# A change to a kernel

A Trainium2 kernel in raw Bass. Each change is traced through the code before it is run; then its result is given, and at the end why.

## The inputs

From the reference program:

~~~python
D_MODEL = 1024
BATCH = 1
SEQ = 1024
DEPTH = 2
N_A_LAYERS = DEPTH // 2
N_B_LAYERS = DEPTH - N_A_LAYERS
M_HEADS = 4
M_V_DIM = D_MODEL // M_HEADS
M_QK_DIM = M_V_DIM // 2
M_CHUNK = 128
GATE_CAP = 15.0
M_IN_DIM = 2 * M_HEADS * M_QK_DIM + 2 * D_MODEL + 2 * M_HEADS
A_HEADS = 16
A_KV_HEADS = 4
A_GROUP = A_HEADS // A_KV_HEADS
A_HEAD_DIM = 64
WINDOW = 128
ROPE_DIM = A_HEAD_DIM // 4
ROPE_THETA = 500000.0
D_FF = 4 * D_MODEL
DEEPNORM_ALPHA = (2 * DEPTH) ** 0.25
DEEPNORM_BETA = (8 * DEPTH) ** -0.25
LN_EPS = 1e-5
RMS_EPS = 1e-6
N_MOD = 6
kernel_name = "yoco_mlstm_swa_sink_hybrid"
F32 = jnp.float32
_drawn_inputs = setup_inputs
def setup_inputs(seed: int = 0) -> dict:
    key = jax.random.key(seed)
    ks = jax.random.split(key, 24)
    nrm = jax.random.normal
    D = D_MODEL
    kv_dim = A_KV_HEADS * A_HEAD_DIM
    x = nrm(ks[0], (BATCH, SEQ, D), F32)
    c = nrm(ks[1], (BATCH, D), F32)
    offsets = jax.random.randint(ks[2], (BATCH, 1), 0, 1024, dtype=jnp.int32)
    positions = offsets + jnp.arange(SEQ, dtype=jnp.int32)[None, :]
    ada_w = nrm(ks[3], (DEPTH, D, N_MOD * D), F32) * (0.1 * D ** -0.5)
    ada_b = nrm(ks[4], (DEPTH, N_MOD * D), F32) * 0.01
    kv_ada_w = nrm(ks[5], (D, 2 * D), F32) * (0.1 * D ** -0.5)
    kv_ada_b = nrm(ks[6], (2 * D,), F32) * 0.01
    a_w_in = nrm(ks[7], (N_A_LAYERS, D, M_IN_DIM), F32) * D ** -0.5
    b_i = nrm(ks[8], (N_A_LAYERS, M_HEADS), F32) * 0.01
    b_f = jnp.linspace(3.0, 6.0, M_HEADS, dtype=F32)[None, :] + nrm(ks[9], (N_A_LAYERS, M_HEADS), F32) * 0.01
    a_b_gates = jnp.concatenate([b_i, b_f], axis=-1)
    a_norm_w = 1.0 + 0.02 * nrm(ks[10], (N_A_LAYERS, D), F32)
    a_w_out = nrm(ks[11], (N_A_LAYERS, D, D), F32) * (D ** -0.5 * DEEPNORM_BETA)
    w_k = nrm(ks[12], (D, kv_dim), F32) * D ** -0.5
    w_v = nrm(ks[13], (D, kv_dim), F32) * (D ** -0.5 * DEEPNORM_BETA)
    w_kv = jnp.concatenate([w_k, w_v], axis=-1)
    b_w_q = nrm(ks[14], (N_B_LAYERS, D, A_HEADS * A_HEAD_DIM), F32) * D ** -0.5
    b_sinks = nrm(ks[15], (N_B_LAYERS, A_HEADS), F32) * 0.5
    b_w_o = nrm(ks[16], (N_B_LAYERS, A_HEADS * A_HEAD_DIM, D), F32) * ((A_HEADS * A_HEAD_DIM) ** -0.5 * DEEPNORM_BETA)
    mlp_w_up = nrm(ks[17], (DEPTH, D, D_FF), F32) * D ** -0.5
    mlp_w_down = nrm(ks[18], (DEPTH, D_FF, D), F32) * (D_FF ** -0.5 * DEEPNORM_BETA)
    ln_g = 1.0 + 0.02 * nrm(ks[19], (2 * DEPTH, D), F32)
    ln_b = 0.02 * nrm(ks[20], (2 * DEPTH, D), F32)
    return {"x": x, "c": c, "positions": positions, "ada_w": ada_w, "ada_b": ada_b,
            "kv_ada_w": kv_ada_w, "kv_ada_b": kv_ada_b, "a_w_in": a_w_in, "a_b_gates": a_b_gates,
            "a_norm_w": a_norm_w, "a_w_out": a_w_out, "w_kv": w_kv, "b_w_q": b_w_q,
            "b_sinks": b_sinks, "b_w_o": b_w_o, "mlp_w_up": mlp_w_up, "mlp_w_down": mlp_w_down,
            "ln_g": ln_g, "ln_b": ln_b}
def setup_inputs(seed=0):
    import zlib
    import numpy as np
    out = dict(_drawn_inputs(seed))
    spreads = {}
    factors = {'ada_b': 4.497,
     'kv_ada_w': 4.989,
     'kv_ada_b': 30.505,
     'a_norm_w': 26.567,
     'b_sinks': 38.656}
    for name, (base, spread) in spreads.items():
        noise = np.random.default_rng([zlib.crc32(name.encode()), seed]).standard_normal(out[name].shape)
        drawn = base * np.exp(spread * noise) if base else spread * noise
        out[name] = __import__('jax').numpy.asarray(drawn.astype(out[name].dtype))
    for name, factor in factors.items():
        out[name] = (out[name] * factor).astype(out[name].dtype)
    return out
~~~

## The kernel

This version passes the check below. Parts that the changes do not touch are left out, as marked.

~~~python
import math
from contextlib import ExitStack
import numpy as np
import concourse.bass as bass
from concourse import mybir
F32 = mybir.dt.float32
F32R = mybir.dt.float32r
I32 = mybir.dt.int32
ALU = mybir.AluOpType
ACT = mybir.ActivationFunctionType
P = 128
S = 1024
D = 1024
DFF = 4 * D
T = S // P
K = D // P
HALF = 512
H = 4
DV = D // H
HC = H * T
AH = 16
UNITS = AH // 4 * T
PAIRS = UNITS // 2
# ... lines 24 to 26 left out
RH = ROT // 2
# ... lines 28 to 34 left out
TWO_PI = (6.28125, 1.9350051879882812e-3, 3.0199159819733e-7)
# ... lines 36 to 56 stand in the diff
W_Q = W_KV + 4
# ... lines 58 to 61 left out
RING = 3
def slot_of(w):
    for first in (W_MLP0, W_MLP1):
# ... lines 65 to 72 left out
def former_in_slot(w):
    for first in (W_MLP0, W_MLP1):
# ... lines 75 to 80 left out
    before = [x for x in range(w) if slot_of(x) == slot_of(w)]
# ... lines 82 to 90 left out
QUADRANT = {"P7": (1, 1), "P4": (1, 0), "P2": (0, 0), "P1": (0, 0), "P6": (1, 0), "P5": (1, 1), "P3": (0, 1)}
PLAIN_GROUPS = 8 + 16
UPS = ("P7", "P4", "P2", "P1", "P6", "P5", "P3")
# ... lines 94 to 112 left out
def load_order():
    out = []
    def ada(v, first=0, end=K):
# ... lines 116 to 132 stand in the diff
    w(18, 19)
    ada(G_M0, 0, 3)
    w(20)
    ada(G_M0, 3, 5)
# ... lines 137 to 165 stand in the diff
WEIGHTS_BEFORE = [sum(x[0] == "w" for x in COUNTED[:n]) for n in range(N_STAGE + 1)]
# ... lines 167 to 176 stand in the diff
OPERAND_HIS, W_SUMS, H_SUMS = 14 * len(SEVEN) + 8, 4 * len(SEVEN), 4 * len(SEVEN)
# ... lines 178 to 187 left out
    out, first = "", {}
    def add(name, what):
        nonlocal out
        first[name] = len(out)
# ... lines 192 to 213 left out
ENGINES, FIRST = group_engines()
QUERY_GROUP = {x: FIRST["q"] + n for n, x in enumerate(QUERY)}
ACT_BEFORE = [ENGINES[:g].count("A") for g in range(len(ENGINES) + 1)]
DVE_BEFORE = [ENGINES[:g].count("D") for g in range(len(ENGINES) + 1)]
PASSES = [W_V, W_V + 4, W_O, W_O + 4, W_OUT, W_OUT + 4, W_KV, W_Q, W_Q + 4, W_OP, W_OP + 4]
def early_release(w):
    for n, first in enumerate(PASSES):
# ... lines 221 to 224 left out
    for first, name in ((W_MLP0, "mlp0"), (W_MLP1, "mlp1")):
# ... lines 226 to 234 left out
    for first, names in ((W_OP, ("op0", "op1b")), (W_KV, ("kv", "kv")), (W_OUT, ("out0", "out1b")),
                         (W_O, ("o0", "o1b")), (W_V, ("v", "v"))):
# ... lines 237 to 243 left out
def build(nc, stream, early, xt, x, consts, out):
    ctx = ExitStack()
    def sb(name, shape, dt=F32, where=ctx):
        return where.enter_context(nc.sbuf_tensor(name, shape, dt))
    def sem(name):
        return ctx.enter_context(nc.semaphore(name))
    with ctx:
        resid = sb("resid", [P, T, H * (DV + 1)])
# ... lines 252 to 260 left out
        stage = sb("stage", [P, 2, D])
        with ExitStack() as a:
            spare_r = sb("spare_r", [P, 2, D], F32R, where=a)
        scratch = sb("scratch", [P, 2, HALF])
# ... lines 265 to 288 left out
        with ExitStack() as a:
            rope = sb("rope", [P, T, 2 * ROT], where=a)
            angle = sb("angle", [P, T, RH], where=a)
            turns = sb("turns", [P, T, RH], where=a)
            sinks = sb("sinks", [P, AH], where=a)
            posi = sb("posi", [P, T], I32, where=a)
# ... lines 295 to 307 left out
        lnrows = sb("lnrows", [P, 2, D])
        with ExitStack() as a:
            qk = sb("qk", [P, T, D], where=a)
# ... lines 311 to 330 left out
        ulo_dram = nc.dram_tensor("ulo_dram", (len(UPS), P, 4, HALF), F32, kind="Internal").ap()
        stage_loaded = [sem("stage_loaded0"), sem("stage_loaded1")]
        early_in = [[sem(f"early_in{vec}_{k}") for k in range(K)] for vec in range(2)]
        mod_bias_in = sem("mod_bias_in")
# ... lines 335 to 341 stand in the diff
        early_sum = sem("early_sum")
        loads_used = sem("loads_used")
# ... lines 344 to 346 left out
        group_done = sem("group_done")
# ... lines 348 to 355 left out
        sum_read = sem("sum_read")
# ... lines 357 to 361 left out
        gate_v = sem("gate_v")
        diag_ready = sem("diag_ready")
        d_ready = sem("d_ready")
        rows_out = sem("rows_out")
# ... lines 366 to 372 stand in the diff
        s_ready = sem("s_ready")
# ... lines 374 to 379 left out
        hs_ready = sem("hs_ready")
# ... lines 381 to 387 stand in the diff
        ut_ready = sem("ut_ready")
# ... lines 389 to 404 left out
        w_sums = sem("w_sums")
# ... lines 406 to 412 stand in the diff
        spilled = [sem(f"spilled{t}") for t in range(T)]
# ... lines 414 to 427 left out
        resid_in = sem("resid_in")
# ... lines 429 to 500 left out
        SUM_PLACES = (("P7", (0, 1)), ("P4", (1, 0)), ("P6", (1, 1)), ("P5", (0, 0)))
# ... lines 502 to 515 left out
        def down_bank(first, product, t):
            if product in ("P2", "P7", "P4"):
                return M if t == RING else (first + t) % RING
# ... lines 519 to 524 stand in the diff
        @block.sync
        def _(sp):
            sp.dma_start(cs[:, 0, :], consts["c"]).then_inc(c_in, 16)
            for vec in range(2):
                for k in range(K):
                    sp.dma_start(early_chunk(vec, k),
                                 early[2 * vec + k // 4][:, k % 4 * D:(k % 4 + 1) * D]).then_inc(early_in[vec][k], 16)
            for k in range(K):
                if k < 2:
                    sp.dma_start(stage[:, k, :], stream[k]).then_inc(stage_loaded[k], 16)
                sp.dma_start(resid[:, k, 0:S], xt[k]).then_inc(xt_in[k], 16)
            def load_pairs(start, end, shift):
                with sp.Fori(start // 2, end // 2) as i:
                    for b in range(2):
                        sp.wait_ge(loads_used, 2 * i + (b - 1))
                        sp.dma_start(stage[:, b, :], stream[2 * i + (b + shift)]).then_inc(stage_loaded[b], 16)
            def load_one(n):
# ... lines 542 to 560 stand in the diff
                cut = slice((int(name[2]) - 1) * HALF, int(name[2]) * HALF)
                src = stream.rearrange("(c j) p n -> c j p n", j=2)[row // 2 + 4 * i, :, :, cut]
                sp.dma_start(dst, src.rearrange("j p n -> p j n")).then_inc(landed, 16)
            def down_row(m, name, q, i):
                n = GATE_BASE[m] + 4 * q + CHUNK_ROWS.index(name)
                sp.wait_ge(loads_used, n - 1 + 4 * i)
# ... lines 567 to 579 left out
            def store_sum(m, n):
                sp.wait_ge(u_sum_lo, 4 * m + n + 1)
                dst, parts = ulo_dram[UPS.index(SUM_PLACES[n][0])], sum_parts(n)
# ... lines 583 to 654 left out
        def _(pool):
# ... lines 656 to 662 left out
            def chunk_rows(w, c, dst, landed):
                src = rows_dram[w].rearrange("(h t) n -> t h n", t=T)[c]
                pool.dma_start(dst, src.partition_broadcast(P)).then_inc(landed, 16)
# ... lines 666 to 671 stand in the diff
# ... lines 672 to 684 left out
# ... lines 685 to 691 stand in the diff
            def norm_scale(ln, t):
                j = t % 2
                pool.wait_ge(moments_ready, T * ln + t + 1)
                step.mark(pool.tensor_scalar(rstd[:, j, :], moments[:, j, 1:2], LN_EPS, None, ALU.add))
                step.mark(pool.tensor_tensor(rstd[:, j, :], rstd[:, j, :], neghalf[:, 0:1], ALU.pow))
# ... lines 697 to 705 stand in the diff
                norm_scale(0, t)
            def mlp_sums(m):
# ... lines 708 to 715 left out
                pool.wait_ge(group_done, first + 2)
                pool.dma_start(lnrows[:, 1, :], consts["ln_b"][2 * m].partition_broadcast(P)).then_inc(rows_in, 16)
# ... lines 718 to 723 stand in the diff
            for t in range(T):
                norm_scale(1, t)
            pool.wait_ge(group_done, FIRST["kv"])
            pool.dma_start(mask[:], consts["mask"]).then_inc(att_in, 16)
# ... lines 728 to 739 left out
            for p in range(PAIRS):
# ... lines 741 to 743 left out
# ... lines 744 to 750 stand in the diff
# ... lines 751 to 754 left out
            pool.wait_ge(group_done, both_start(FIRST["mlp1"], CHUNKS - 1) + 10)
# ... lines 756 to 768 left out
        def _(act):
# ... lines 770 to 776 left out
            def split(n, w, i=0, per=0):
# ... lines 778 to 781 left out
                former = former_in_slot(w)
# ... lines 783 to 792 left out
            for k in range(K):
# ... lines 794 to 797 left out
                act.activation(resid[:, k, HALF:S], resid[:, k, HALF:S], ACT.Identity, scale=mulv[:, 0, k:k + 1],
# ... lines 799 to 801 left out
# ... lines 802 to 807 stand in the diff
                    act.activation(qk[:, 4 * half:4 * half + 4, n * P:(n + 1) * P],
# ... lines 809 to 1093 left out
            def mlp_through(m):
                mlp_up(m)
                act.wait_ge(group_done, FIRST[MLP[m]] + 8)
                first = both_start(FIRST[MLP[m]], 1)
                sum_high(m, 0)
                sum_high(m, 1)
                sum_high(m, 2)
                high_in_place(m, 1)
                high_in_place(m, 2)
                sum_high(m, 3)
                both_up_hi(m, first, "P7", 0, 0, -16)
                high_in_place(m, 3)
                with act.Fori(0, len(SEVEN)) as i:
                    both_up(m, first, 0, i)
                both_up(m, both_start(FIRST[MLP[m]], end), len(SEVEN), 0, last=True)
# ... lines 1109 to 1229 left out
        def _(v):
# ... lines 1231 to 1238 left out
            def ada(vec, k):
                total = total_of(vec)
                if k == 0:
                    if vec == G_F1:
# ... lines 1243 to 1260 stand in the diff
                for k in range(first, end):
                    ada(vec, k)
            def take_mod(vec):
                v.wait_ge(sum_done, SUM_NUMBER[vec] + 1)
                dst = mods[:, vec, :]
                v.tensor_tensor(dst, ps[:, SUM_BANK.get(vec, M), 0:K], dst, ALU.add).then_inc(sum_read, 1)
# ... lines 1267 to 1280 left out
            def preps(*blocks):
                for w in blocks:
                    scale(NUMBER["w", w], w)
                    low(NUMBER["w", w], w)
            def preps_and_parts(w):
                preps(w)
                for part in BESIDE_QK[w]:
                    adas(*part)
            def modulation(j, sc, sh, ln=None, inv=1.0):
                v.wait_ge(sum_read, max(SUM_NUMBER.get(x, 0) for x in (sc, sh)) + 1)
                step.mark(v.tensor_scalar(mulv[:, j, :], mods[:, sc, :], 1.0, inv, ALU.add, ALU.mult))
                if ln is None:
                    step.mark(v.tensor_copy(addv[:, j, :], mods[:, sh, :]))
                    return
                step.mark(v.tensor_tensor(addv[:, j, :], mulv[:, j, :], fcols[:, 3 + ln, :], ALU.mult))
                step.mark(v.tensor_tensor(addv[:, j, :], addv[:, j, :], mods[:, sh, :], ALU.add))
                step.mark(v.tensor_tensor(mulv[:, j, :], mulv[:, j, :], fcols[:, ln, :], ALU.mult))
# ... lines 1298 to 1346 left out
            for half in range(2):
                rows = slice(64 * half, 64 * half + 64)
                at = 64 * half
# ... lines 1350 to 1356 stand in the diff
                            gt[:, 0, :].rearrange("p (g t) -> p g t", t=T), ALU.add).then_inc(gate_v, 1)
            v.wait_ge(gate_e, 3)
            v.tensor_scalar(gt[:, 1, :], gt[:, 2, :], CAP, None, ALU.mult).then_inc(gate_v, 1)
            v.wait_ge(gate_e, 4)
            e, e1, rest, log = gt[:, 2, 0:HC], gt[:, 2, HC:2 * HC], gt[:, 3, HC:2 * HC], gt[:, 3, 0:HC]
            v.tensor_scalar(e1, e, 1.0, None, ALU.add).then_inc(gate_v, 1)
# ... lines 1363 to 1396 left out
            v.tensor_scalar(negm[:], row[:, 4, :], -1.0, None, ALU.mult).then_inc(gate_v, 1)
            v.tensor_tensor(row[:, 7, :], row[:, 2, :], row[:, 4, :], ALU.add).then_inc(gate_v, 1)
            preps_and_parts(10)
# ... lines 1400 to 1408 stand in the diff
                v.wait_ge(group_done, g + 1)
                dst = resid[:, t, :].rearrange("p (h n) -> p h n", h=H)[:, 2 * nh:2 * nh + 2, 0:DV]
                v.tensor_copy(dst, ps[:, g % RING, :].rearrange("p (h n) -> p h n", h=2)).then_inc(dve_evac, 1)
            def weigh(c):
# ... lines 1413 to 1419 stand in the diff
                                dmat[:].rearrange("p h n -> p (h n)"), ALU.mult).then_inc(s_ready, 1)
            for tile in range(2 * T):
                nh, t = divmod(tile, T)
# ... lines 1423 to 1433 stand in the diff
                    weigh(0)
            def two_heads(t, pair):
                return qk[:, t, :].rearrange("p (a b n) -> p a b n", a=2, b=2)[:, :, pair, :]
# ... lines 1437 to 1451 left out
            def update(c, h):
                if c == 0:
                    v.wait_ge(state_done, h + 1)
                    v.tensor_copy(cstate[:, h, :], ps[:, M, 0:DV + 1]).then_inc(c_updated, 1)
                elif c < T - 1:
                    v.wait_ge(state_done, H * c + h + 1)
                    v.scalar_tensor_tensor(cstate[:, h, :], cstate[:, h, :],
                                           cols[:, 4, h * T + c:h * T + c + 1],
                                           ps[:, M, 0:DV + 1], ALU.mult, ALU.add).then_inc(c_updated, 1)
            for c in range(T):
                if c + 1 < T:
# ... lines 1463 to 1470 stand in the diff
                ada(G_M0, c)
# ... lines 1472 to 1519 left out
            def make_lo(event, t):
                for j in range(2):
                    v.wait_ge(ut_hi, 2 * (event + t) + j + 1)
                    cut = slice(t * P, (t + 1) * P)
# ... lines 1524 to 1530 stand in the diff
                                          turns[:, 0, :].unsqueeze(1).to_broadcast([P, T, RH]), ALU.mult))
                step.mark(v.tensor_scalar(turns[:], angle[:], 1.0 / (2 * math.pi), ROUNDER, ALU.mult, ALU.add))
                step.mark(v.tensor_scalar(turns[:], turns[:], -ROUNDER, None, ALU.add))
                for part in TWO_PI:
                    step.mark(v.scalar_tensor_tensor(angle[:], turns[:], -part, angle[:], ALU.mult, ALU.add))
                step.mark(v.tensor_scalar(angle[:], angle[:], PI_IN, -PI_IN, ALU.min, ALU.max))
                step.mark(v.tensor_scalar(turns[:], angle[:], math.pi / 2, None, ALU.add))
                wrap = rope[:, :, 0:RH]
                step.mark(v.tensor_scalar(wrap, turns[:], math.pi, -2 * math.pi, ALU.is_gt, ALU.mult))
                step.mark(v.tensor_tensor(turns[:], turns[:], wrap, ALU.add))
                v.tensor_scalar(turns[:], turns[:], PI_IN, -PI_IN, ALU.min, ALU.max).then_inc(angle_ready, 1)
            add_bias(G_M0)
            for t in range(T):
# ... lines 1544 to 1546 left out
                if t == T - 2:
                    preps(26, 27)
                apply_gate(1, t)
                if t >= 1:
# ... lines 1551 to 1556 stand in the diff
            take_u(TR_HS, T - 1, fcols[:, 6, :], None)
            make_lo(TR_HS, T - 1)
            def half_stats(ln, t, half):
                if t >= LAG:
                    v.wait_ge(xhat_ready, T * ln + t - 1)
# ... lines 1562 to 1567 left out
            def add_out(g, t, nh, alpha):
                v.wait_ge(group_done, g + 1)
# ... lines 1570 to 1583 stand in the diff
            for t in range(T):
                g = half_group("out1", t)
# ... lines 1586 to 1599 stand in the diff
# ... lines 1600 to 1655 left out
            def both_chunk(m, first, q, i, last=False):
                def gate(j):
# ... lines 1658 to 1661 left out
                    col = (1, 1, 0, 0)[j]
# ... lines 1663 to 1687 left out
                def add(product, *tiles):
                    for t in tiles:
                        n = 4 * DOWNS.index(product) + t
                        v.wait_ge(group_done, first + 14 + n + 1 + BOTH_GROUPS * i)
                        former = {"P1": "P2", "P6": "P4", "P5": "P7"}.get(product)
# ... lines 1693 to 1701 left out
# ... lines 1702 to 1707 stand in the diff
# ... lines 1708 to 1841 left out
            def mlp_through(m, tail, between=None):
                mlp_chunk(m)
                with v.Fori(0, len(SEVEN)) as i:
                    both_chunk(m, both_start(FIRST[MLP[m]], 1), 0, i)
                both_chunk(m, both_start(FIRST[MLP[m]], CHUNKS - 1), len(SEVEN), 0, last=True)
                if between:
                    between()
                last_downs(m, tail)
# ... lines 1850 to 1868 left out
            def tail_kv(t, nh):
# ... lines 1870 to 1872 left out
                if t == T - 1:
                    preps(98, 99)
                norm(1, t, (1,))
                if t >= LAG:
# ... lines 1877 to 1883 stand in the diff
# ... lines 1884 to 1955 left out
            def totals(n):
                p, cut = n // 2, slice(n % 2 * GROUP, (n % 2 + 1) * GROUP)
                small = att[:, p % 2]
                v.wait_ge(exp_ready, n + 1)
                step.mark(v.tensor_tensor(small[:, 5, cut], small[:, 2, cut], small[:, 4, cut], ALU.add))
                v.reciprocal(small[:, 5, cut], small[:, 5, cut]).then_inc(den_ready, 1)
            def out_lo(p):
# ... lines 1963 to 1965 left out
# ... lines 1966 to 1972 stand in the diff
# ... lines 1973 to 1975 left out
# ... lines 1976 to 1982 stand in the diff
                if t == T - 2:
                    totals(0)
                    totals(1)
                    preps(106, 107)
            for p in range(PAIRS):
                more = p + 1 < PAIRS
# ... lines 1989 to 1995 left out
                for w in LATE.get(p - 1, ()):
# ... lines 1997 to 2007 stand in the diff
                    scale(NUMBER["w", 115], 115)
# ... lines 2009 to 2053 left out
        def _(pe):
# ... lines 2055 to 2058 left out
            def need(w):
                pe.wait_ge(loads_used, NUMBER["w", w] + 1)
            def sum_vector(vec):
# ... lines 2062 to 2069 stand in the diff
                    pe.wait_ge(sum_read, SUM_NUMBER[vec] - (1 if vec in SUM_BANK else 0))
                for k in range(K):
                    last = pe.matmul(ps[:, bank, k:k + 1], total[:, k * P:(k + 1) * P], ones[:, 0:1], start=True,
                                     stop=True)
                last.then_inc(sum_done, 1)
# ... lines 2075 to 2089 left out
            def by_token(g, w0, t, part=(0, 1, 2, 3)):
                for j in part:
# ... lines 2092 to 2097 left out
                    for kk in range(2):
                        k = 2 * j + kk
                        cut, col = slice(t * P, (t + 1) * P), slice(kk * HALF, (kk + 1) * HALF)
# ... lines 2101 to 2151 left out
            def qk_head(n, halves=(0, 1)):
                need(n)
                for half in halves:
# ... lines 2155 to 2158 left out
                    for k in range(K):
                        col = slice(k * P, (k + 1) * P)
# ... lines 2161 to 2185 left out
            row = scratch[0:HC].rearrange("p a (b n) -> p (a b) n", n=P)
            pe.wait_ge(gate_v, 7)
            for j, r in enumerate((2, 4)):
# ... lines 2189 to 2209 stand in the diff
# ... lines 2210 to 2221 left out
            for nh in range(2):
# ... lines 2223 to 2234 stand in the diff
                if n:
# ... lines 2236 to 2253 left out
            for c in range(T):
                if c + 1 < T:
# ... lines 2256 to 2266 stand in the diff
                by_token(FIRST["o0"] + c, W_O, c, part=(2,))
# ... lines 2268 to 2270 left out
            for t in range(T):
# ... lines 2272 to 2277 left out
                if t >= 1:
                    pe.wait_ge(gated, T + t)
                    transpose_tile(TR_HS, t - 1, qk[:, t - 1, :], by_pairs=True)
# ... lines 2281 to 2287 stand in the diff
                    transpose_tile(TR_HS, T - 1, qk[:, T - 1, :], by_pairs=True)
            def normed(event, ln, t):
                pe.wait_ge(xhat_ready, T * ln + t + 1)
# ... lines 2291 to 2300 left out
            def mlp_chunk(m):
                first, w0, event = FIRST[MLP[m]], (W_MLP0, W_MLP1)[m], (TR_LN0, TR_LN2)[m]
                load0 = NUMBER["w", w0 + CHUNK_LOADS[0]]
                for u in range(8):
# ... lines 2305 to 2311 left out
                    for k in range(K):
                        col = slice(k * P, (k + 1) * P)
# ... lines 2314 to 2320 left out
                for d in range(16):
# ... lines 2322 to 2326 left out
                    cut, col = slice(t * P, (t + 1) * P), slice(nh * HALF, (nh + 1) * HALF)
# ... lines 2328 to 2373 left out
            def mlp_through(m, tail=None):
                mlp_chunk(m)
                with pe.Fori(0, len(SEVEN)) as i:
                    both_chunk(m, both_start(FIRST[MLP[m]], 1), 0, i)
                first = both_start(FIRST[MLP[m]], CHUNKS - 1)
                both_chunk(m, first, len(SEVEN), 0, last=True)
                pe.wait_ge(act_evac, ACT_BEFORE[first] + 6)
                pe.wait_ge(w_low, D_LOWS * (m + 1))
                for d in range(16):
                    t, nh = d // 2, d % 2
                    g = first + 14 + d
                    if d in (0, 8):
                        pe.wait_ge(h_low, H_LOWS * m + 7 * len(SEVEN) + (2 if d == 0 else 4))
                    if d >= RING:
                        wait_evac(pe, g)
                    for f in range(4):
                        h = ((H11, H12), (H21, H22))[t // 4][f // 2]
                        w = ((B11, B21), (B12, B22))[nh][f // 2]
                        cut = slice(t % 4 * P, (t % 4 + 1) * P)
                        last_one = product(ps[:, g % RING, :], place_r(LAST_H_HI[h])[:, f % 2, cut],
                                           place_r(h)[:, f % 2, cut], place_r(LAST_D_HI[w])[:, f % 2, :],
                                           place_r(w)[:, f % 2, :], f == 0, f == 3)
                    last_one.then_inc(group_done, 1)
                    if tail and nh == 1 and t >= LAG:
                        if t == LAG:
                            pe.wait_ge(act_evac, ACT_BEFORE[first] + 8)
                        tail(t - LAG)
# ... lines 2401 to 2526 left out
    ada = [f["ada_w"][0].reshape(K, P, 6, D), f["kv_ada_w"].reshape(K, P, 2, D), f["ada_w"][1].reshape(K, P, 6, D)]
# ... lines 2528 to 2548 left out
    stream = np.empty((N_LOADS, P, D), np.float32)
    for n, x in enumerate(ORDER):
        stream[n] = blocks[x[1]] if x[0] == "w" else ada[where[x[1]][0]][x[2], :, where[x[1]][1]]
    early = np.stack([ada[0][4 * half:4 * half + 4, :, which] for which in (1, 0) for half in range(2)])
# ... lines 2553 to 2584 left out
~~~

## The check

Each version is built for the chip and then run in the instruction-level simulator with its race detector on. The run must end, and the outputs must be finite and agree with the reference within bounds. A version can fail by a data race, a semaphore race, a deadlock, NaN or inf, wrong values, a read of memory that it has not written, or a refusal by the build. The simulator fills memory that was never written with NaN and refuses most reads of bytes that still belong to an earlier tile. The race detector takes semaphore waits and drains, with what follows from them, as order. Queue order serves between TensorE's matmuls and transposes, except in the row-tile case below; on another engine it does not order a compute instruction's write after an earlier compute instruction's read, whatever the distance. It also counts as data races, when nothing orders them, two engines on one PSUM bank and 32-partition quadrant, reads included; two matmuls from different row tiles of one tiling mode into one bank and quadrant; and two Pool instructions in which different Q7 cores both read or both write the same 16 partitions, the cores being counted from each operand's start partition. A wait on an engine's compute instruction covers its earlier compute instructions. Most reads of SBUF or PSUM bytes last written under another tensor's name are refused, padding included.

## Change 1, to the kernel above

~~~diff
--- before.py
+++ after.py
@@ -36,21 +36,21 @@
 PI_IN = 3.1415925
 SC_M0, SH_M0, G_M0, SH_F0, SC_F0, G_F0, SH_KV, SC_KV, SH_M1, SC_M1, G_M1, SH_F1, SC_F1, G_F1 = range(14)
 NVEC = 14
-SUMMED = [SC_M0, SH_F0, SC_F0, SH_KV, SC_KV, SH_F1, SH_M1, SC_M1, SC_F1, G_M1, G_F1]
+SUMMED = [SC_M0, SH_F0, SC_F0, SH_KV, SC_KV, SH_M1, SC_M1, G_M1, SH_F1, SC_F1, G_F1]
 SUM_NUMBER = {v: n for n, v in enumerate(SUMMED)}
 SUM_BANK = {v: 6 + n % 2 for n, v in enumerate(SUMMED[1:8])}
-IN_GATE_ROW = (SH_KV, SC_KV, SH_M1, SC_M1, G_M1)
-SIDE = (SH_F1, SC_F1)
-SUMMED_BEFORE = {SC_F0: SH_F0, SH_F1: SC_F0, SC_F1: SH_F1, G_M0: SC_F1, G_F0: G_F1,
-                 SC_KV: SH_KV, SH_M1: SC_KV, SC_M1: SH_M1, G_M1: SC_M1}
-BESIDE_QK = {7: [(SH_F0, 0, 3)], 8: [(SH_F0, 3, 6)], 9: [(SH_F0, 6, 8)], 10: [(SC_F0, 0, 4)], 11: [(SC_F0, 4, 8)],
-             12: [(SH_KV, 0, 4)], 13: [(SH_KV, 4, 8)]}
-BESIDE_V = {t: (v, 2 * n, 2 * n + 2) for first, v in ((1, SC_KV), (5, SH_M1), (9, SC_M1)) for n, t in
-            enumerate(range(first, first + 4))}
-BESIDE_V.update({13: (G_M1, 0, 3), 14: (G_M1, 3, 6), 15: (G_M1, 6, 8)})
-BESIDE_O1 = {t: (G_F1, t - 2, t - 1) for t in range(2, 8)}
-BESIDE_OUT0 = {0: (G_F1, 6, 7), 1: (G_F1, 7, 8), 2: (G_F0, 0, 2), 3: (G_F0, 2, 3), 4: (G_F0, 3, 5), 5: (G_F0, 5, 6),
-               6: (G_F0, 6, 8)}
+IN_GATE_ROW = (SC_F0, SC_KV, SC_M1, SH_F1)
+SUMMED_BEFORE = {SH_KV: SH_F0, SC_KV: SC_F0, SH_M1: SH_KV, SC_M1: SC_KV, G_M1: SH_M1, SH_F1: SC_M1, SC_F1: G_M1,
+                 G_M0: SC_F1, G_F0: G_F1}
+BESIDE_QK = {6: [(SH_F0, 0, 4)], 7: [(SH_F0, 4, 8)], 8: [(SC_F0, 0, 4)], 9: [(SC_F0, 4, 8)], 10: [(SH_KV, 0, 4)],
+             11: [(SH_KV, 4, 8)], 12: [(SC_KV, 0, 4)], 13: [(SC_KV, 4, 8)]}
+BESIDE_V = [[(SH_M1, 0, 3)], [(SH_M1, 3, 6)], [(SH_M1, 6, 8), (SC_M1, 0, 1)], [(SC_M1, 1, 4)], [(SC_M1, 4, 7)],
+            [(SC_M1, 7, 8), (G_M1, 0, 2)], [(G_M1, 2, 5)], [(G_M1, 5, 6)], [(G_M1, 6, 8)], [(SH_F1, 0, 1)],
+            [(SH_F1, 1, 2), (SC_F1, 0, 1)], [(SH_F1, 2, 3), (SC_F1, 1, 3)], [(SH_F1, 3, 4), (SC_F1, 3, 4)],
+            [(SH_F1, 4, 5), (SC_F1, 4, 6)], [(SH_F1, 5, 6), (SC_F1, 6, 8)], [(SH_F1, 6, 8)]]
+BESIDE_O1 = {t: (G_F1, t - 4, t - 3) for t in range(4, 8)}
+BESIDE_OUT0 = {0: (G_F1, 4, 5), 1: (G_F1, 5, 6), 2: (G_F1, 6, 7), 3: (G_F1, 7, 8), 4: (G_F0, 0, 2), 5: (G_F0, 2, 4),
+               6: (G_F0, 4, 6), 7: (G_F0, 6, 8)}
 W_QK, W_V, W_O, W_OUT, W_MLP0 = 0, 8, 16, 24, 32
 CHUNKS = DFF // HALF
 W_KV = W_MLP0 + 8 * CHUNKS
@@ -116,17 +116,14 @@
         out.extend(("ada", v, k) for k in range(first, end))
     def w(*blocks):
         out.extend(("w", b) for b in blocks)
-    w(0, 1, 2, 3, 4, 5, 6)
-    for block in range(7, 14):
-        w(block)
-        for part in BESIDE_QK[block]:
-            ada(*part)
-    in_v = len(out)
+    w(*range(14))
     for tile in range(2 * T):
         if tile == T - 1:
             w(14, 15)
-        if tile in BESIDE_V:
-            ada(*BESIDE_V[tile])
+        for vec, first, end in BESIDE_V[tile]:
+            for k in range(first, end):
+                if not in_side(vec, k):
+                    ada(vec, k, k + 1)
         if tile in (T + 1, T + 2):
             w(7 + tile)
     after_v = len(out)
@@ -137,29 +134,38 @@
     w(21)
     ada(G_M0, 5, K)
     w(22, 23)
-    for t in range(2, T):
+    for t in range(4, T):
         if t in (4, T - 2):
             w(*((24, 25) if t == 4 else (26, 27)))
         ada(*BESIDE_O1[t])
     w(28, 29)
-    for t in range(T - 1):
+    for t in range(T):
+        if t == T - 1:
+            w(30, 31)
         ada(*BESIDE_OUT0[t])
-    w(30, 31, 32, 33)
+    w(32, 33)
     w(*[W_MLP0 + j for j in CHUNK_LOADS])
     early = len(out)
     w(*range(96, 118))
     w(*[W_MLP1 + j for j in CHUNK_LOADS])
-    return out, early, in_v, after_v
-IN_TURN, N_EARLY, IN_V, AFTER_V = load_order()
-IN_V, AFTER_V = IN_V + IN_V % 2, AFTER_V + AFTER_V % 2
+    return out, early, after_v
+def in_side(vec, k):
+    return vec in (SH_F0, SC_F0, SH_KV, SC_KV, SH_M1, SC_M1, G_M1) or vec == SH_F1 and k < 6
+SIDE = [(vec, k) for parts in (*BESIDE_QK.values(), *BESIDE_V) for vec, first, end in parts for k in range(first, end)
+        if in_side(vec, k)]
+SIDE_SLOT = [(0, 1, 2, 3)[n % 4] if n < 16 else (2, 3)[n % 2] if n < 24 else (4, 5, 6)[n % 3] if n < 56 else 4
+             for n in range(len(SIDE))]
+SIDE_SEM = [(0, 1, 2, 3, 0, 1, 2)[x] for x in SIDE_SLOT]
+IN_TURN, N_EARLY, AFTER_V = load_order()
+AFTER_V += AFTER_V % 2
 GATED = 4 * (CHUNKS - 1)
 N_STAGE = len(IN_TURN) + GATED
 GATE_BASE = (N_EARLY, N_STAGE)
 MLP_BLOCKS = [[("w", w) for w in range(first + 8, first + 8 * CHUNKS)] for first in (W_MLP0, W_MLP1)]
 ORDER = (IN_TURN[:N_EARLY] + MLP_BLOCKS[0] + IN_TURN[N_EARLY:] + MLP_BLOCKS[1] +
-         [("ada", v, k) for v in SIDE for k in range(K)])
+         [("ada", v, k) for v, k in SIDE])
 CHUNK_BASE = (N_EARLY, len(IN_TURN) + len(MLP_BLOCKS[0]))
-SIDE_BASE = len(ORDER) - len(SIDE) * K
+SIDE_BASE = len(ORDER) - len(SIDE)
 N_LOADS = len(ORDER)
 COUNTED = IN_TURN[:N_EARLY] + [("gate", n) for n in range(GATED)] + IN_TURN[N_EARLY:]
 NUMBER = {x: n for n, x in enumerate(COUNTED)}
@@ -167,10 +173,30 @@
 SCALED_BEFORE = [sum(x[0] == "w" and is_scaled(x[1]) for x in COUNTED[:n]) for n in range(N_STAGE + 1)]
 assert sorted(x[1] for x in ORDER if x[0] == "w") == list(range(N_W))
 assert N_EARLY % 2 == 0 and N_STAGE % 2 == 0 and len(MLP_BLOCKS[0]) % 2 == 0
-LOADED_THROUGH = [NUMBER["w", 13] + 1 + K // 2]
-for _tile in range(1, 2 * T):
-    LOADED_THROUGH.append(LOADED_THROUGH[-1] + (2 if _tile == T - 1 else 1 if _tile in (T + 1, T + 2) else 0) +
-                          BESIDE_V[_tile][2] - BESIDE_V[_tile][1])
+def issue_order():
+    taken = [("w", w) for w in range(6)]
+    for w in range(6, 14):
+        taken += [("w", w)] + [("ada", vec, k) for vec, first, end in BESIDE_QK[w] for k in range(first, end)]
+    for tile in range(2 * T):
+        taken += [("w", w) for w in ((14, 15) if tile == T - 1 else ())]
+        taken += [("ada", vec, k) for vec, first, end in BESIDE_V[tile] for k in range(first, end)]
+        taken += [("w", w) for w in ((7 + tile,) if tile in (T + 1, T + 2) else ())]
+    out = []
+    for x in taken:
+        if x[0] == "ada" and in_side(*x[1:]):
+            n = SIDE.index(x[1:])
+            later = [m for m in range(n + 1, len(SIDE)) if SIDE_SLOT[m] == SIDE_SLOT[n]]
+            if later:
+                out.append(("side", later[0]))
+        elif NUMBER[x] + 2 < AFTER_V:
+            out.append(("turn", NUMBER[x] + 2))
+        if x == ("w", 2):
+            out += [("side", n) for n in range(4)]
+        if x == ("w", 11):
+            out += [("side", 24), ("side", 25)]
+        if x == ("ada", SH_KV, 6):
+            out.append(("side", 26))
+    return out
 CHUNK_ROWS = ("b12", "b22", "b11", "b21", "a21", "a22", "a11", "a12")
 N_BOTH = len(SEVEN) + 1
 H_LOWS, D_LOWS, POOL_LOWS = 7 * len(SEVEN) + 4, 4 * len(SEVEN) + 4, 3 * len(SEVEN)
@@ -335,7 +361,7 @@
         shift_sums = sem("shift_sums")
         second_row = sem("second_row")
         second_row_taken = sem("second_row_taken")
-        side_in = sem("side_in")
+        side_in = [sem(f"side_in{n}") for n in range(4)]
         side_used = sem("side_used")
         first_mod = sem("first_mod")
         u_made_by_act = sem("u_made_by_act")
@@ -366,7 +392,6 @@
         negm_in = sem("negm_in")
         winter_in = sem("winter_in")
         s_made = sem("s_made")
-        q_weighted = sem("q_weighted")
         k_turned = sem("k_turned")
         raw_ready = sem("raw_ready")
         d_masked = sem("d_masked")
@@ -381,7 +406,6 @@
         state_done = sem("state_done")
         c_updated = sem("c_updated")
         gated = sem("gated")
-        x_in = sem("x_in")
         tr_done = sem("tr_done")
         tr_taken = [sem("tr_taken0"), sem("tr_taken1")]
         ut_hi = sem("ut_hi")
@@ -406,7 +430,6 @@
         w_low = sem("w_low")
         w_low_by_pool = sem("w_low_by_pool")
         operand_hi = sem("operand_hi")
-        rope_in = sem("rope_in")
         angle_ready = sem("angle_ready")
         sin_ready = sem("sin_ready")
         att_in = sem("att_in")
@@ -519,6 +542,12 @@
             return X + t
         def total_of(vec):
             return gate_row[:, 0:D] if vec in IN_GATE_ROW else acc[:]
+        def side_place(slot):
+            if slot < 4:
+                half, col = slot % 2, 2 * HALF - 4 * P + slot // 2 * 2 * P
+                return qk[:, 4 * half:4 * half + 4, col:col + 2 * P]
+            part = scratch[:].rearrange("p a n -> p (a n)") if slot == 4 else lnrows[:, slot - 5, :]
+            return part.rearrange("p (a n) -> p a n", a=4)
         def loaded(eng, n, i=0, per=0):
             eng.wait_ge(stage_loaded[n % 2], 16 * (n // 2 + 1) + 8 * per * i)
         block = ctx.enter_context(nc.Block())
@@ -542,19 +571,22 @@
                 sp.wait_ge(loads_used, n - 1)
                 sp.dma_start(stage[:, n % 2, :], stream[n]).then_inc(stage_loaded[n % 2], 16)
             def load_side(n):
-                if n:
-                    sp.wait_ge(side_used, n)
+                former = [x for x in range(n) if SIDE_SLOT[x] == SIDE_SLOT[n]]
+                if former:
+                    sp.wait_ge(side_used, former[-1] + 1)
+                elif SIDE_SLOT[n] < 4:
+                    sp.wait_ge(early_sum, K)
                 else:
                     sp.wait_ge(gate_m, 6)
-                sp.dma_start(scratch[:].rearrange("p a n -> p (a n)"), stream[SIDE_BASE + n]).then_inc(side_in, 16)
-            load_pairs(2, IN_V, 0)
-            load_side(0)
-            tile = 1
-            for n in range(IN_V, AFTER_V):
-                load_one(n)
-                while tile < 2 * T and n + 1 >= LOADED_THROUGH[tile - 1]:
-                    load_side(tile)
-                    tile += 1
+                    sp.wait_ge(gate_v, 11)
+                dst = side_place(SIDE_SLOT[n])
+                src = stream[SIDE_BASE + n]
+                sp.dma_start(dst, src.rearrange("p (a n) -> p a n", a=4)).then_inc(side_in[SIDE_SEM[n]], 16)
+            for kind, n in issue_order():
+                if kind == "turn":
+                    load_one(n)
+                else:
+                    load_side(n)
             load_pairs(AFTER_V, N_EARLY, 0)
             def chunk_row(m, name, q, i, dst, landed):
                 row = CHUNK_BASE[m] + 8 * q + (4 if name[0] == "b" else 0) + 2 * (int(name[1]) - 1)
@@ -666,6 +698,8 @@
             def fetch_rows(c):
                 if c:
                     pool.wait_ge(s_ready, c)
+                else:
+                    pool.wait_ge(side_used, 56)
                 chunk_rows(1, c, decay_rows[:].rearrange("p (h n) -> p h n", h=H), winter_in)
                 chunk_rows(0, c, dmat[:], negm_in)
             def mask_decay(c):
@@ -685,7 +719,7 @@
             pool.wait_ge(num_done, H * T)
             pool.wait_ge(state_done, H * (T - 1))
             for t in range(T):
-                pool.dma_start(resid[:, t, 0:D], x[t * P:(t + 1) * P, :]).then_inc(x_in, 16)
+                pool.dma_start(resid[:, t, 0:D], x[t * P:(t + 1) * P, :]).then_inc(resid_in, 16)
             def load_rows(j):
                 for r, src in enumerate(("ln_g", "ln_b")):
                     pool.dma_start(lnrows[:, r, :], consts[src][j].partition_broadcast(P)).then_inc(rows_in, 16)
@@ -697,9 +731,9 @@
                 pool.tensor_scalar(nmr[:, j, :], moments[:, j, 0:1], -1.0, rstd[:, j, :], ALU.mult,
                                    ALU.mult).then_inc(ln_ready, 1)
             pool.wait_ge(hs_ready, H * T)
-            pool.dma_start(sinks[:], consts["sinks"].partition_broadcast(P)).then_inc(rope_in, 16)
-            pool.dma_start(posi[:], consts["positions"]).then_inc(rope_in, 16)
-            pool.dma_start(turns[:, 0, :], consts["inv_freq"].partition_broadcast(P)).then_inc(rope_in, 16)
+            pool.dma_start(sinks[:], consts["sinks"].partition_broadcast(P)).then_inc(att_in, 16)
+            pool.dma_start(posi[:], consts["positions"]).then_inc(att_in, 16)
+            pool.dma_start(turns[:, 0, :], consts["inv_freq"].partition_broadcast(P)).then_inc(att_in, 16)
             pool.wait_ge(gated, 2 * T)
             load_rows(0)
             for t in range(T):
@@ -718,6 +752,8 @@
                 pool.wait_ge(rows_ready, (2, 5)[m])
                 pool.wait_ge(dve_evac, DVE_BEFORE[first])
                 for t in range(T):
+                    if t == T // 2:
+                        pool.wait_ge(group_done, first + 14)
                     pool.tensor_tensor(resid[:, t, 0:D], resid[:, t, 0:D], lnrows[:, 1, :],
                                        ALU.add).then_inc(h_by_pool, 1)
             mlp_sums(0)
@@ -744,7 +780,7 @@
                 if 0 <= t < T:
                     pool.wait_ge(scores, 2 * (T + t) + 2)
                     if t:
-                        pool.wait_ge(resid_in, 16 * t)
+                        pool.wait_ge(resid_in, 16 * (T + t))
                     pool.dma_start(resid[:, t, 0:D], resid_dram[t]).then_inc(resid_in, 16)
             pool.wait_ge(pv_done, UNITS)
             pool.wait_ge(h_written, 2 * T)
@@ -802,6 +838,8 @@
                 act.activation(uhi[:, k, :], resid[:, k, 0:S], ACT.Copy).then_inc(u_hi, 1)
             splits(2, 3)
             def evac_qk(n, halves=(0, 1)):
+                if n >= 4:
+                    act.wait_ge(side_used, 14 if n < 6 else 24)
                 for half in halves:
                     g = FIRST["qk"] + 2 * n + half
                     act.wait_ge(group_done, g + 1)
@@ -1243,18 +1281,21 @@
                         v.wait_ge(group_done, FIRST["gm0"] + 2)
                     elif vec in SUMMED_BEFORE:
                         v.wait_ge(sum_done, SUM_NUMBER[SUMMED_BEFORE[vec]] + 1)
-                if vec in SIDE:
-                    n = K * SIDE.index(vec) + k
-                    v.wait_ge(side_in, 16 * (n + 1))
-                    src, used, before = scratch[:].rearrange("p a n -> p (a n)"), side_used, n
+                if in_side(vec, k):
+                    n = SIDE.index((vec, k))
+                    v.wait_ge(side_in[SIDE_SEM[n]], 16 * SIDE_SEM[:n + 1].count(SIDE_SEM[n]))
+                    src, used, total = side_place(SIDE_SLOT[n]), side_used, total.rearrange("p (a n) -> p a n", a=4)
                 else:
                     n = NUMBER["ada", vec, k]
                     loaded(v, n)
-                    src, used, before = stage[:, n % 2, :], loads_used, n
+                    src, used = stage[:, n % 2, :], loads_used
                 if k == 0:
                     ins = v.tensor_scalar(total, src, cs[:, 0, 0:1], None, ALU.mult)
                 else:
-                    v.wait_ge(used, before)
+                    if in_side(vec, k - 1):
+                        v.wait_ge(side_used, SIDE.index((vec, k - 1)) + 1)
+                    else:
+                        v.wait_ge(loads_used, NUMBER["ada", vec, k - 1] + 1)
                     ins = v.scalar_tensor_tensor(total, src, cs[:, 0, k:k + 1], total, ALU.mult, ALU.add)
                 ins.then_inc(used, 1)
             def adas(vec, first, end):
@@ -1350,7 +1391,8 @@
                 last = v.tensor_tensor(picked[rows, half, :], ident[rows, at:at + 8], ident[rows, at + 32:at + 40],
                                        ALU.add)
             last.then_inc(gate_v, 1)
-            preps(2, 3, 4, 5, 6)
+            preps(2, 3, 4, 5)
+            preps_and_parts(6)
             v.wait_ge(gate_m, 2)
             v.tensor_tensor(gt[:, 1, :].rearrange("p (g t) -> p g t", t=T),
                             ps[:, M, 0:T * 8].rearrange("p (t g) -> p g t", g=8),
@@ -1400,9 +1442,10 @@
             v.wait_ge(gate_m, 6)
             v.tensor_copy(cols[:], ps[:, M, 0:5 * HC].rearrange("p (a n) -> p a n", a=5)).then_inc(gate_v, 1)
             v.memset(resid[:].rearrange("p t (h n) -> p t h n", h=H)[:, :, :, DV:DV + 1], 1.0)
+            take_mod(SH_F0)
             preps_and_parts(11)
-            take_mod(SH_F0)
             preps_and_parts(12)
+            take_mod(SC_F0)
             preps_and_parts(13)
             def evac_v(nh, t):
                 g = FIRST["v"] + T * nh + t
@@ -1413,7 +1456,7 @@
                 v.wait_ge(winter_in, 16 * (c + 1))
                 v.wait_ge(s_made, c + 1)
                 v.tensor_tensor(qk[:, c, 0:H * P], decay_rows[:], qk[:, c, 0:H * P],
-                                ALU.mult).then_inc(q_weighted, 1)
+                                ALU.mult)
                 v.wait_ge(d_masked, c + 1)
                 v.wait_ge(k_turned, c + 1)
                 v.tensor_tensor(qk[:, c, H * P:2 * H * P], ps[:, X, :],
@@ -1423,11 +1466,10 @@
                 if tile == T - 1:
                     preps(14, 15)
                 evac_v(nh, t)
-                for vec in {0: (SC_F0,), 2: (SH_KV,), 6: (SC_KV,), 9: (SH_F1,), 10: (SH_M1,), 14: (SC_M1,)}.get(tile, ()):
+                for vec in {0: (SH_KV,), 2: (SC_KV,), 4: (SH_M1,), 8: (SC_M1,), 10: (G_M1,)}.get(tile, ()):
                     take_mod(vec)
-                ada(SIDE[nh], t)
-                if tile in BESIDE_V:
-                    adas(*BESIDE_V[tile])
+                for part in BESIDE_V[tile]:
+                    adas(*part)
                 if tile in (T + 1, T + 2):
                     preps(7 + tile)
                 if tile == T + 4:
@@ -1463,8 +1505,8 @@
                     weigh(c + 1)
                 take_raw(c, 0)
                 if c == 0:
+                    take_mod(SH_F1)
                     take_mod(SC_F1)
-                    take_mod(G_M1)
                 update(c, 0)
                 if c == 0:
                     preps(19)
@@ -1524,7 +1566,7 @@
                     v.tensor_tensor(ulo[:, 4 * j:4 * j + 4, cut], u_whole[:, 4 * j:4 * j + 4, cut],
                                     fr(uhi[:, 4 * j:4 * j + 4, cut]), ALU.subtract).then_inc(ut_ready, 1)
             def angles():
-                v.wait_ge(rope_in, 48)
+                v.wait_ge(att_in, 48)
                 pos = rope[:, 0, 0:T]
                 step.mark(v.tensor_copy(pos, posi[:]))
                 step.mark(v.tensor_tensor(angle[:], pos.unsqueeze(2).to_broadcast([P, T, RH]),
@@ -1551,6 +1593,7 @@
                     take_u(TR_HS, t - 1, fcols[:, 6, :], None)
                 if t >= 2:
                     make_lo(TR_HS, t - 2)
+                if t >= 4:
                     adas(*BESIDE_O1[t])
             make_lo(TR_HS, T - 2)
             preps(28, 29)
@@ -1570,14 +1613,13 @@
                 dst = resid[:, t, nh * HALF:(nh + 1) * HALF]
                 v.scalar_tensor_tensor(dst, dst, alpha, ps[:, g % RING, :], ALU.mult,
                                        ALU.add).then_inc(dve_evac, 1)
-            v.wait_ge(x_in, 16 * T)
+            v.wait_ge(resid_in, 16 * T)
             for t in range(T):
                 if t == T - 1:
                     preps(30, 31)
                 add_out(FIRST["out0"] + t, t, 0, ALPHA)
-                if t < T - 1:
-                    adas(*BESIDE_OUT0[t])
-                if t == 3:
+                adas(*BESIDE_OUT0[t])
+                if t == 6:
                     take_mod(G_F1)
             modulation(1, SC_F0, SH_F0, ln=0)
             add_bias(G_F0)
@@ -1586,14 +1628,6 @@
                 add_out(g, t, 1, ALPHA)
                 v.wait_ge(dve_evac, DVE_BEFORE[g] + 1)
                 norm(0, t)
-                if t == 0:
-                    angles()
-                if t == 1:
-                    modulation(2, SC_KV, SH_KV, ln=1)
-                if t == 2:
-                    modulation(3, SC_M1, SH_M1, ln=1)
-                if t == 3:
-                    modulation(4, SC_F1, SH_F1, ln=2)
                 if t == 4:
                     gate_row_made("gf0")
                     preps(32, 33)
@@ -1702,6 +1736,8 @@
                 if last:
                     both_up_low(m, "P1", q, i)
                     gate(3)
+                    if m == 0:
+                        angles()
                     both_up_low(m, "P6", q, i)
                     up_add(3, 0, H11)
                     low(B12, B12, LAST_D_HI[B12], 1, w_low)
@@ -1877,7 +1913,12 @@
                     key_input(t - LAG)
                 if t > LAG:
                     make_lo(TR_KV, t - LAG - 1)
-            mlp_through(0, tail_kv, between=lambda: preps(96, 97))
+            def before_tail():
+                preps(96, 97)
+                modulation(2, SC_KV, SH_KV, ln=1)
+                modulation(3, SC_M1, SH_M1, ln=1)
+                modulation(4, SC_F1, SH_F1, ln=2)
+            mlp_through(0, tail_kv, between=before_tail)
             make_lo(TR_KV, T - LAG - 1)
             key_input(T - 2)
             make_lo(TR_KV, T - 2)
@@ -1966,7 +2007,7 @@
                 v.tensor_tensor(ulo[:, 4 * m:4 * m + 4, cut], ps[:, X + 3, :].rearrange("p (k n) -> p k n", k=4),
                                 fr(uhi[:, 4 * m:4 * m + 4, cut]), ALU.subtract).then_inc(at_ready, 1)
             def affine_kv(t):
-                v.wait_ge(resid_in, 16 * (t + 1))
+                v.wait_ge(resid_in, 16 * (T + t + 1))
                 v.wait_ge(rows_ready, 3)
                 step.mark(v.tensor_tensor(resid[:, t, 0:D], resid[:, t, 0:D], lnrows[:, 1, :], ALU.mult))
                 v.tensor_tensor(resid[:, t, 0:D], resid[:, t, 0:D], acc[:], ALU.add).then_inc(h_written, 1)
@@ -1976,7 +2017,7 @@
             for t in range(T):
                 rotate_q(0, t)
                 if t == T - 4:
-                    v.wait_ge(att_in, 16)
+                    v.wait_ge(att_in, 64)
                     maxima(0, 0)
                 if t == T - 3:
                     maxima(0, 1)
@@ -1997,11 +2038,10 @@
                     low(NUMBER["w", w], w)
                 for w in LATE.get(p, ()):
                     scale(NUMBER["w", w], w)
-                if more:
-                    totals(2 * p + 2)
                 if p >= T:
                     affine_kv(p - T)
                 if more:
+                    totals(2 * p + 2)
                     totals(2 * p + 3)
                 if not more:
                     scale(NUMBER["w", 114], 114)
@@ -2062,8 +2102,8 @@
                 total, bank = total_of(vec), SUM_BANK.get(vec, M)
                 if vec == SC_M0:
                     pe.wait_ge(early_sum, K)
-                elif vec in SIDE:
-                    pe.wait_ge(side_used, K * (SIDE.index(vec) + 1))
+                elif in_side(vec, K - 1):
+                    pe.wait_ge(side_used, SIDE.index((vec, K - 1)) + 1)
                 else:
                     pe.wait_ge(loads_used, NUMBER["ada", vec, K - 1] + 1)
                 if vec != SC_M0:
@@ -2189,21 +2229,22 @@
                 last = pe.matmul(ps[0:1, M, j * HC:(j + 1) * HC], row[:, r, P - 1:P], ident[0:HC, 0:HC],
                                  start=True, stop=True)
             last.then_inc(gate_m, 1)
+            sum_vector(SH_F0)
             qk_head(4)
             pe.wait_ge(gate_v, 8)
             pe.matmul(ps[0:HC, M, 0:1], gt[0:1, 2, HC:2 * HC], ones[0:1, 0:1], start=True,
                       stop=True).then_inc(gate_m, 1)
-            sum_vector(SH_F0)
             qk_head(5)
             pe.wait_ge(gate_e, 6)
             for j, src in enumerate((row[:, 3, :], winter[:], row[:, 5, :], row[:, 6, :])):
                 pe.transpose(ps[:, M, j * HC:(j + 1) * HC], src, ident[0:HC, 0:HC])
             pe.matmul(ps[:, M, 4 * HC:5 * HC], winter[:, P - 1:P].to_broadcast([HC, P]), ident[0:HC, 0:HC],
                       start=True, stop=True).then_inc(gate_m, 1)
+            sum_vector(SC_F0)
             for n in (6, 7):
                 qk_head(n)
             pe.wait_ge(gate_v, 11)
-            sum_vector(SC_F0)
+            sum_vector(SH_KV)
             def scores_and_keys(c):
                 if c:
                     pe.wait_ge(s_ready, c)
@@ -2223,12 +2264,12 @@
                 for t in range(T):
                     g = FIRST["v"] + T * nh + t
                     by_token(g, W_V + 4 * nh, t)
-                    for vec in {1: (SH_KV,), 5: (SC_KV,), 8: (SH_F1,), 9: (SH_M1,), 13: (SC_M1,)}.get(T * nh + t, ()):
+                    for vec in {1: (SC_KV,), 3: (SH_M1,), 7: (SC_M1,), 9: (G_M1,)}.get(T * nh + t, ()):
                         sum_vector(vec)
                     if nh == 1 and t == 2:
                         scores_and_keys(0)
             pe.wait_ge(dve_evac, 16)
-            pe.wait_ge(sum_read, SUM_NUMBER[SC_M1] + 1)
+            pe.wait_ge(sum_read, SUM_NUMBER[G_M1] + 1)
             def numerators(c, pair):
                 pe.wait_ge(s_ready, c + 1)
                 n = 2 * c + pair
@@ -2256,11 +2297,11 @@
                     scores_and_keys(c + 1)
                 numerators(c, 0)
                 if c == 0:
-                    sum_vector(SC_F1)
+                    sum_vector(SH_F1)
                 by_token(FIRST["o0"] + c, W_O, c, part=(0, 1))
                 if c == 0:
-                    sum_vector(G_M1)
-                    pe.wait_ge(sum_read, SUM_NUMBER[G_M1] + 1)
+                    sum_vector(SC_F1)
+                    pe.wait_ge(sum_read, SUM_NUMBER[SC_F1] + 1)
                 state(c, 0)
                 numerators(c, 1)
                 state(c, 1)
@@ -2281,7 +2322,7 @@
             for t in range(T):
                 pe.wait_ge(ut_ready, 2 * (TR_HS + t) + 2)
                 by_token(FIRST["out0"] + t, W_OUT, t)
-                if t == 2:
+                if t == 4:
                     sum_vector(G_F1)
                 if t == 0:
                     pe.wait_ge(gated, 2 * T)
~~~

### Trace

1. Hunks, in order.
 - Vector tables: `SUMMED`, `IN_GATE_ROW`, `SUMMED_BEFORE` and `BESIDE_*` are redrawn.
 - `load_order`: seven modulation vectors, plus `SH_F1` k<6, leave the staged stream for `SIDE`; `SIDE_SLOT`, `SIDE_SEM` and `issue_order` are new.
 - Semaphores: `side_in` becomes four; `q_weighted`, `x_in` and `rope_in` go.
 - `side_place`: slots 0-3 in `qk`, slot 4 in `scratch`, slots 5-6 in `lnrows`.
 - SP: `load_side` and a loop over `issue_order()`.
 - Pool: `fetch_rows(0)` waits `side_used` 56; `resid_in` and `att_in` absorb two semaphores; a `group_done` wait is added in `mlp_sums`.
 - Act: `evac_qk` waits `side_used` 14 or 24.
 - Vector: `ada` reads side places; `take_mod`, `angles` and `modulation` move; `totals` shifts.
 - PE: `sum_vector` calls move (banks 6, 7 and M).

2. Contents of `SIDE`. The parts give SH_F0 as 0-7, SC_F0 8-15, SH_KV 16-23, SC_KV 24-31, SH_M1 32-39, SC_M1 40-47, G_M1 48-55 and SH_F1 k=0..5 as 56-61, so 62 loads. Slots are n%4 for n<16; 2,3 alternating for 16-23; 4,5,6 by n%3 for 24-55 (24 to 4, 25 to 5, 26 to 6); slot 4 afterwards. Semaphores are 0,1,2,3 for slots 0-3 and again 0,1,2 for slots 4,5,6.

3. Are the `qk` slots clear before the head evacuations? Slots 0 and 1 cover columns 512-767 (heads 4, 5); their last loads are 12 and 13. `act.wait_ge(side_used, 14 if n < 6 else 24)` covers 13 for heads 4-5, and 24 covers loads 22 and 23 of slots 2 and 3, columns 768-1023. The writes go under the name `qk`, as do the later ones. This closes for the side reads.

4. Is a slot refilled before its read is over? `sp.wait_ge(side_used, former[-1] + 1)` names the previous load of the same slot. Load 16 in slot 2 waits for 15, covering load 14; load 27 in slot 4 waits for 25, covering 24; load 56 waits for 55, covering 54. Vector adds to `side_used` in index order, so reuse of bytes closes.

5. Can SP block in a cycle at load 24, which waits `gate_m` 6 and `gate_v` 11? Before it come `("turn", 13)` and loads up to 21. `preps_and_parts(10)`, ahead of the `cols` copy that makes `gate_v` 11, needs sides 16-19. These are issued as 14-17 are taken. Load 13 itself waits `loads_used` 12, block 11's release, after the copy on Vector. Those waits form no cycle.

6. Semaphores are shared between slots 0/4, 1/5 and 2/6. Can an old-slot load and a new-slot load be in flight on one semaphore? For semaphore 0 the last old load is 12, consumed in `preps_and_parts(9)`; load 24 issues after `loads_used` 12, which Vector reaches later. For semaphore 1 load 13 is likewise consumed before 25. Both close.

7. Semaphore 2: the last slot-2 load is 22 and the first slot-6 load is 26. Unrolling `issue_order` around block 11:
 - `("w", 11)` gives turn 13, then sides 24 and 25.
 - `("ada", SH_KV, 4)` is index 20, giving side 22, after `side_used` 21.
 - `("ada", SH_KV, 5)` is index 21, giving side 23, after `side_used` 22.
 - `("ada", SH_KV, 6)` is index 22. It has no later load in its slot, and `out.append(("side", 26))` follows.

8. What does `load_side(26)` wait for? `former` is empty, since nothing earlier is in slot 6; `SIDE_SLOT[26] < 4` is false. Only `gate_m` 6 and `gate_v` 11 remain, both already met. The strongest preceding SP wait is `side_used` 22, which says index 21 is consumed. Index 22 adds the 23rd count. So 26 is issued with nothing showing that load 22 has landed or that Vector has passed its wait.

9. Vector's wait for 22 is `v.wait_ge(side_in[2], 16 * SIDE_SEM[:23].count(2))`. Semaphore 2 carries 2, 6, 10, 14, 16, 18, 20, 22: eight loads, so 128. Before load 22 the value is 112. Loads 22 and 26 both add 16, and either's increments, or a mixture, can lift 112 to 128. Does the shared SP queue order them? The Trainium skill's DMA page says completion is not FIFO per issuing engine, and that two transfers in flight on one semaphore can satisfy a wait before the first has landed, asking for one semaphore per in-flight slot. So queue order does not close this.

10. Could Vector always be past index 22 when 26 issues? Load 22 issues only after index 20 is used; index 21 was loaded earlier, and its `scalar_tensor_tensor` releases SP to issue 23 and then 26 at once. Nothing holds SP for the landing of 22. The next SP item, turn 14, waits `loads_used` 13, block 12's release, but it comes after 26. The overlap follows from the printed program.

11. Accumulators and sums. SH_KV reuses `acc` after `sum_done` for SH_F0; SC_KV reuses `gate_row` after SC_F0; the chain SH_M1, SC_M1, G_M1, SH_F1, SC_F1 each waits for the sum two places back. PE's `SUM_NUMBER - 1` read wait matches two alternating banks: SH_KV in bank 6 needs `sum_read` 2, SC_M0 and SH_F0 taken. SH_F1 and SC_F1 go through M after `sum_read` 8 and 9. `in_side(vec, k - 1)` switches SH_F1 from side to stage at k=6, waiting `side_used` 62. These close.

12. Merged semaphores. `resid_in` reaches 128 from the x loads, all waited for before the output additions, then rises one load at a time: `16 * (T + t)` matches. `att_in` reaches 48 from three loads; the mask makes 64 and waits `group_done` at FIRST["kv"], whose preceding groups need Vector's last-chunk work after `angles`. The counts agree. The Act consumer of `angle_ready` is left out, so whether the move of `angles` suits its position is not shown.

13. Removing `q_weighted`: PE waits `s_ready`, incremented by a later Vector instruction, and that covers the weighted queries. `fetch_rows(0)` waits `side_used` 56, reached at tile 8 before `weigh(0)`. Both close.

14. Weighing. The clear fault is on `side_in[2]`: loads 22 and 26 are in flight together, and Vector's wait for 128 can be met by either one's increments. The result would also be a possible stale read, but the semaphore itself is the first thing wrong. No deadlock is shown, and the byte-reuse paths traced close. The forecast is a semaphore race at the SH_KV k=6 step.

Verdict before the run: it fails with a semaphore race (chance of passing: 17 in 100).

### Result

The version failed with a semaphore race.

~~~text
SemaphoreRace: DVE (I-3538) waits for semaphore $124 side_in2 >= 128, which can be met by SP (I-154) (incremented it to 128) and also by SP (I-159) (incremented it to 144): on hardware the wait may pass after either.
~~~

## Trying a fix

Steps 7 to 10 found it: SP's I-154 is side load 22, raising `side_in2` to 128; I-159 is load 26, raising it to 144; DVE's I-3538 is the index-22 wait. The first load of slots 4 to 6 must wait for its semaphore's former load to be consumed.

~~~diff
--- before.py
+++ after.py
@@ -580,4 +580,6 @@
                     sp.wait_ge(gate_m, 6)
                     sp.wait_ge(gate_v, 11)
+                    shared = [x for x in range(n) if SIDE_SEM[x] == SIDE_SEM[n]]
+                    sp.wait_ge(side_used, shared[-1] + 1)
                 dst = side_place(SIDE_SLOT[n])
                 src = stream[SIDE_BASE + n]
~~~

Loads 24, 25 and 26 now wait for `side_used` 13, 14 and 23, so each follows the Vector wait that counted the previous load on its semaphore. Loads 22 and 23 are issued before 26, so Vector can reach 23 without it and no cycle arises. All counts stay. What remains is a hidden second fault, chiefly the moved `angles`, whose Act consumer is left out, or the merged `att_in`. Chance of passing: 82 in 100.

The patched version passed the check.

The run confirms that ordering load 26 after the use of load 22 clears the race; the patched version was not run on a chip. The patch cures the fault. It gives up the overlap of load 26 with the landing of load 22. Of the three added waits only that of load 26 orders anything new: before loads 24 and 25 SP has already waited for `side_used` 20, at load 21. The check found no other place to mend.

## Why change 1 failed

The deciding rule is the one the Trainium skill's DMA page gives: two DMAs in flight on one semaphore can satisfy a wait before the first has landed. Before the change, one buffer had one semaphore, and each side load waited for the use of the load before it. On a chip Vector could read stale bytes in slot 2 and spoil the `SH_KV` total (not run).

The trace in hindsight. Steps 7 to 10 decided it, and they hold. Step 1 is false in one item: `SH_F1` does not leave the staged stream, since the old `SIDE = (SH_F1, SC_F1)` already held it; its k=6 and 7 and all of `SC_F1` join that stream instead. The verdict does not rest on this item. The result bears out step 9: the shared SP queue does not order the completion of the two loads. The patched version's pass supports the checks of slot reuse and of the merged `resid_in` and `att_in` in the simulator only. Step 12 left the Act consumer of `angle_ready` open because its lines are left out; the passing run met no fault there. The trace named no second fault beyond the stale read that follows from this one, and the patched version showed none.

To carry over. When one DMA semaphore serves several buffers, check each load against a wait that counts the load before it on that semaphore but not the load itself: its increments must be ordered after that wait or after the increments that the wait counted. A wait kept per buffer does not by itself give that order.
